# A change to a kernel

A Trainium2 kernel in raw Bass. Each change is traced through the code before it is run; then its result is given, and at the end why.

## The inputs

From the reference program:

~~~python
D_MODEL = 2048
BATCH = 1
SEQ = 256
DEPTH = 1
GMLP_CHUNK = 128
GMLP_GROUPS = 4
GMLP_GROUP_DIM = 128
GMLP_WIDTH = GMLP_GROUPS * GMLP_GROUP_DIM
DN_HEADS = 8
DN_HEAD_DIM = 128
DN_WIDTH = DN_HEADS * DN_HEAD_DIM
DN_CONV = 4
DN_CHUNK = 64
XA_HEADS = 4
XA_HEAD_DIM = 128
XA_WIDTH = XA_HEADS * XA_HEAD_DIM
N_MEM = 256
MIX_WIDTH = GMLP_WIDTH + DN_WIDTH + XA_WIDTH
EPS = 1e-6
SEG_WIDTHS = (GMLP_WIDTH, GMLP_WIDTH, GMLP_WIDTH,
              DN_WIDTH, DN_WIDTH, DN_WIDTH, DN_WIDTH, DN_HEADS, DN_HEADS,
              XA_WIDTH, XA_WIDTH)
IN_WIDTH = sum(SEG_WIDTHS)
SPLIT_POINTS = tuple(sum(SEG_WIDTHS[:i + 1]) for i in range(len(SEG_WIDTHS) - 1))
CHUNK = 64
Q_BLOCK = 2 * CHUNK
HEAD_DIM = 128
SB_HEADS = 8
FOX_HEADS = 8
SB_WIDTH = SB_HEADS * HEAD_DIM
FOX_WIDTH = FOX_HEADS * HEAD_DIM
IN_SPLITS = [SB_WIDTH, SB_WIDTH, SB_WIDTH,
             FOX_WIDTH, FOX_WIDTH, FOX_WIDTH,
             FOX_HEADS,
             D_MODEL, D_MODEL]
PEER_HEADS = 8
def setup_inputs(seed=0):
    out = dict(first_inputs(seed))
    for name, value in second_inputs(seed + 1).items():
        if name != "x":
            out[name + "_2"] = value
    return out
def setup_inputs(seed=0):
    import zlib
    import numpy as np
    out = dict(_drawn_inputs(seed))
    spreads = {}
    factors = {'mem_norm_g': 4.917,
     'norm_mix_gain_2': 2.681,
     'norm_final_gain_2': 7.358,
     'norm_ffn_gain_2': 4.768}
    for name, (base, spread) in spreads.items():
        noise = np.random.default_rng([zlib.crc32(name.encode()), seed]).standard_normal(out[name].shape)
        drawn = base * np.exp(spread * noise) if base else spread * noise
        out[name] = __import__('jax').numpy.asarray(drawn.astype(out[name].dtype))
    for name, factor in factors.items():
        out[name] = (out[name] * factor).astype(out[name].dtype)
    return out
~~~

## The kernel

This version passes the check below. Parts that the changes do not touch are left out, as marked.

~~~python
import concourse.bass as bass
from concourse import mybir
from concourse.alu_op_type import AluOpType as ALU
from contextlib import ExitStack
F32 = mybir.dt.float32
F32R = mybir.dt.float32r
U32 = mybir.dt.uint32
ACT = mybir.ActivationFunctionType
AX = mybir.AxisListType.X
P = 128
D = 2048
KT = D // P
S = 256
TT = S // P
EPS = 1e-6
SCALE = float(P) ** -0.5
NEG_INF = -1e30
DN_HEADS = 8
HEADS = 8
XA_HEADS = 4
GROUPS = 4
CHUNK = 64
CHUNKS = S // CHUNK
LEVELS = 6
TAPS = 4
TOPK = 16
RING = 4
HALF = KT // 2
KV_UNITS, IN_UNITS, OUT_UNITS, IN2_UNITS, BR_UNITS = 8, 52, KT, 80, KT // 2 * 2
EXPERT_CHUNKS = 8
CHUNK_UNITS = 2 * KT
U_KV = 0
U_IN = U_KV + KV_UNITS
U_OUT = U_IN + IN_UNITS
U_IN2 = U_OUT + OUT_UNITS
U_BR = U_IN2 + IN2_UNITS
U_OUT2 = U_BR + BR_UNITS
U_Q = U_OUT2 + OUT_UNITS
U_EXP = U_Q + OUT_UNITS
U_END = U_EXP + EXPERT_CHUNKS * CHUNK_UNITS
IDENT, ONES, TRI_LE, TRI_LT, TRI_GT, C64_LE, C64_GT, IOTA, LEVEL0 = range(9)
NCONST = LEVEL0 + LEVELS
G_MEM, G_LN, G_FINAL, G_MIX, G_FFN, G_OUT = range(6)
def shape_constants():
    import numpy as np
    a, b = np.arange(P)[:, None], np.arange(P)[None, :]
    same = (a // CHUNK) == (b // CHUNK)
    rows = [a == b, a >= 0 * b, a <= b, a < b, a > b, same & (a <= b), same & (a > b), 0 * a + b]
    for lev in range(LEVELS):
        s = 1 << lev
        rows.append((a // (2 * s) == b // (2 * s)) & (a // s < b // s))
    return np.ascontiguousarray(np.stack([(r + 0 * b).astype(np.float32) for r in rows], 1))
class Chain:
    def __init__(self, eng, sem):
        self.eng, self.sem, self.n, self.steps = eng, sem, 0, 0
    def __call__(self, ins):
        ins.then_inc(self.sem, 1)
        self.n = self.n + 1
        self.steps += 1
        self.eng.wait_ge(self.sem, self.n)
    def loop(self, start, end, per, body):
        base, s0 = self.n, self.steps
        with self.eng.Fori(start, end) as i:
            self.n = i * per + (base - start * per)
            body(i)
        assert self.steps - s0 == per, (self.steps - s0, per)
        self.n = base + (end - start) * per
def program(nc, ap, out, g_dram):
    ctx = ExitStack()
    with ctx:
        base = [16512]
        def at(name, shape, off, dt=F32):
            return nc.alloc_sbuf_tensor_at(name, shape, dt, offset=off)
        def take(nbytes):
            off = base[0]
            base[0] += (nbytes + 31) // 32 * 32
            assert base[0] <= 229344, base[0]
            return off
        def sem(name):
            return ctx.enter_context(nc.semaphore(name))
        K = 1024
# ... lines 82 to 84 left out
        X = at("X", [P, KT, S], take(16 * K))
        o_T = take(16 * K)
        T16 = at("T16", [P, KT, S], o_T)
        o_hi, o_lo = take(16 * K), take(16 * K)
        xhi = at("xhi", [P, KT, S], o_hi, F32R)
        xlo = at("xlo", [P, KT, S], o_lo, F32R)
        cst = at("cst", [P, NCONST, P], take(NCONST * 512))
        gains = at("gains", [P, 6, KT], take(6 * KT * 4))
# ... lines 93 to 97 left out
        A = lambda k: o_A + int(k * K)
        def c(n):
            return cst[:, n, :]
# ... lines 101 to 188 left out
        act_u = at("act_u", [P, 2, S], A(48))
        wt = at("wt", [P, 2, S], A(50))
        unit_ps = ctx.enter_context(nc.psum_tensor("unit_ps", [P, 2, 512], F32))
        ps = ctx.enter_context(nc.psum_tensor("ps", [P, 6, 512], F32))
        psf = ps[:, :, :].rearrange("p b n -> p (b n)")
        raw_in = [sem(f"raw_in{r}") for r in range(RING)]
        hi_ready, lo_ready, pe_half = sem("hi_ready"), sem("lo_ready"), sem("pe_half")
        evac = [sem("evac0"), sem("evac1")]
        v_chain, a_chain = sem("v_chain"), sem("a_chain")
        cst_in, mem_ld, x_ld, ws_ld, sk_ld, out_st = (sem(n) for n in ("cst_in", "mem_ld", "x_ld", "ws_ld", "sk_ld", "out_st"))
# ... lines 199 to 202 left out
        def sg(name):
            if name not in signals:
                signals[name] = sem(name)
            return signals[name]
        block = ctx.enter_context(nc.Block())
        @block.sync
        def _(sp):
# ... lines 210 to 217 left out
            sp.dma_start(X[:], ap["x"]).then_inc(x_ld, 16)
            def load(src, u0, i, j, at_unit=None):
                lead = i * 8 + (2 * (u0 + j) - 6)
                if not (isinstance(lead, int) and lead <= 0):
                    sp.wait_ge(lo_ready, lead)
                n = i * RING + j
                sp.dma_start(raw[:, j, :, :].rearrange("p k m -> p (k m)"),
                             src[bass.ds(n, 1)].rearrange("a p n -> p (a n)")).then_inc(raw_in[j], 16)
            def stream(src, n, u0, first=0):
                with sp.Fori(first, n // RING) as i:
                    for j in range(RING):
                        load(src, u0, i, j)
            for i in range(KV_UNITS // RING):
                for j in range(RING):
# ... lines 232 to 247 left out
        def _(pool):
            def lower(n):
                with pool.Fori(0, n) as i:
                    for j in range(RING):
                        for h in range(2):
                            s = (2 * j + h) % 4
                            pool.wait_ge(hi_ready, i * 8 + (2 * j + h + 1))
                            pool.tensor_tensor(wlo[:, s, :, :], raw[:, j, h * HALF:(h + 1) * HALF, :],
                                               whi[:, s, :, :].bitcast(F32), ALU.subtract).then_inc(lo_ready, 1)
            lower(U_END // RING)
        @block.scalar
        def _(act):
            step = Chain(act, a_chain)
            def conv_unit(i, u0, d):
                j = d % RING
                act.wait_ge(raw_in[j], i * 16 + 16 * ((u0 + d) // RING + 1))
                for h in range(2):
                    lead = i * 8 + (2 * (u0 + d) + h - 3)
                    if not (isinstance(i, int) and lead <= 0):
                        act.wait_ge(pe_half, lead)
                    act.activation(whi[:, (2 * j + h) % 4, :, :], raw[:, j, h * HALF:(h + 1) * HALF, :],
                                   ACT.Copy).then_inc(hi_ready, 1)
            def segment(u0, n, body=None, first=False, last=False):
                def run(i):
                    for j in range(RING):
                        conv_unit(i, u0, j + 1)
                        if body:
                            body(i, j, u0)
                if first:
                    run(0)
                with act.Fori(1 if first else 0, n // RING) as i:
                    run(i)
            def into(dst, func):
                def body(i, j, u0):
                    act.wait_ge(pe_half, i * 8 + (2 * (u0 + j) + 2))
                    act.activation(dst[:, bass.ds(i * RING + j, 1), :], unit_ps[:, j % 2:j % 2 + 1, 0:S], func
                                   ).then_inc(evac[j % 2], 1)
                return body
            def wait_units(u):
                act.wait_ge(evac[0], u // 2)
                act.wait_ge(evac[1], u // 2)
            def norm_squares(n, src):
                for q in range(4):
                    act.activation(T16[:, 4 * q:4 * q + 4, :], src[:, 4 * q:4 * q + 4, :], ACT.Square).then_inc(norm_sq, 1)
            def norm_root(n):
                act.wait_ge(norm_var, n + 1)
                act.activation(rstd[:], rstd[:], ACT.Sqrt).then_inc(norm_std, 1)
            def upper(ready, src=T16):
                for q in range(4):
                    act.wait_ge(*ready[q])
                    act.activation(xhi[:, 4 * q:4 * q + 4, :], src[:, 4 * q:4 * q + 4, :], ACT.Copy).then_inc(lin_hi, 1)
            act.wait_ge(mem_ld, 16)
            norm_squares(0, mem_in)
            conv_unit(0, 0, 0)
            norm_root(0)
            upper([(lin_src, q + 1) for q in range(4)])
            segment(U_KV, KV_UNITS, first=True)
            act.wait_ge(x_ld, 16)
            act.wait_ge(lin_lo, 4)
# ... lines 307 to 316 left out
            segment(U_IN + 24, 4, into(gv, ACT.Gelu_apprx_tanh))
            def silu_conv(i, j, u0):
                act.wait_ge(conv_y, i * 4 + (j + 1))
                act.activation(qkv[:, bass.ds(i * RING + j, 1), :], ycv[:, j % 2:j % 2 + 1, :], ACT.Silu
                               ).then_inc(conv_used, 1)
# ... lines 322 to 331 left out
            step(act.activation(tm8[:, 0, :], gb8[:, 0, :], ACT.Abs))
            step(act.activation(tm8[:, 0, :], tm8[:, 0, :], ACT.Exp, scale=-1.0))
            step(act.activation(tm8[:, 0, :], tm8[:, 0, :], ACT.Ln, bias=1.0))
            act.activation(small[0:8, 4:5], small[0:8, 1:2], ACT.Exp).then_inc(sg("softplus"), 1)
            act.activation(gb8[:, 1, :], psf[0:8, 256:512], ACT.Sigmoid).then_inc(sg("beta"), 1)
            for w in range(2):
                if w:
                    act.wait_ge(sg("qk_scaled"), w)
                else:
                    act.wait_ge(sg("sgu"), 1)
                act.activation(pt[:], qkv[:, 8 - 8 * w:16 - 8 * w, :].rearrange("p h (t n) -> p (h t) n", t=2), ACT.Square).then_inc(sg("qk_sq"), 1)
                act.wait_ge(sg("qk_var"), w + 1)
                act.activation(qt[:], qt[:], ACT.Sqrt).then_inc(sg("qk_std"), 1)
            act.wait_ge(sg("gcol_in"), 1)
            act.activation(ecol[:], gcol[:], ACT.Exp).then_inc(sg("ecol"), 1)
            act.wait_ge(sg("dec_arg"), 16)
            act.activation(expr[:].rearrange("p h n -> p (h n)"), psf[:, 1024:3072], ACT.Exp).then_inc(sg("exp_row"), 1)
            act.activation(dec[:], dec[:], ACT.Exp).then_inc(sg("dec_exp"), 1)
            with act.Fori(0, LEVELS) as lev:
                for g in range(4):
                    act.wait_ge(sg("inv_x"), lev * 4 + (g + 1))
                    act.activation(xt[:, 4 * g:4 * g + 4, :].rearrange("p a n -> p (a n)"), ps[:, 3 * (g % 2), :], ACT.Copy
                                   ).then_inc(sg("inv_xc"), 1)
            act.wait_ge(sg("kcd_mm"), 1)
            act.activation(kcd[:].rearrange("p a n -> p (a n)"), psf[:, 0:2048], ACT.Copy, scale=-1.0).then_inc(sg("kcd"), 1)
            act.wait_ge(sg("odn_full"), 1)
            act.activation(pt[:], odn[:].rearrange("p h (t n) -> p (h t) n", t=2), ACT.Square).then_inc(sg("odn_sq"), 1)
            act.wait_ge(sg("odn_var"), 1)
            act.activation(qt[:], qt[:], ACT.Sqrt).then_inc(sg("odn_std"), 1)
            upper([(sg("mixed_done"), 1)] * 4, mixed)
            segment(U_OUT, OUT_UNITS)
            wait_units(U_IN2)
            norm_squares(2, X)
            norm_root(2)
            act.wait_ge(sg("x2_done"), 1)
            norm_squares(3, X)
            norm_root(3)
            upper([(lin_src, 8 + q + 1) for q in range(4)])
            segment(U_IN2, 16, into(sga, ACT.Sigmoid))
            segment(U_IN2 + 16, 16, into(sgb, ACT.Sigmoid))
            segment(U_IN2 + 32, 48)
            act.wait_ge(sg("f_in"), 1)
            step(act.activation(ft8[:], f8[:], ACT.Abs))
            step(act.activation(ft8[:], ft8[:], ACT.Exp, scale=-1.0))
            act.activation(ft8[:], ft8[:], ACT.Ln, bias=1.0).then_inc(sg("f_ln"), 1)
            act.wait_ge(sg("sb_z"), 1)
            flat_a = za[:].rearrange("p h n -> p (h n)")
            flat_b = zb[:].rearrange("p h n -> p (h n)")
            step(act.activation(flat_a, psf[:, 0:3072], ACT.Abs))
            step(act.activation(flat_a, flat_a, ACT.Exp, scale=-1.0))
            act.activation(flat_a, flat_a, ACT.Ln, bias=1.0).then_inc(sg("sb_ln"), 1)
            act.wait_ge(sg("sb_arg"), 1)
            act.activation(flat_b, flat_b, ACT.Exp).then_inc(sg("sb_exp"), 1)
            act.wait_ge(sg("fx_max"), 1)
            for n in range(16):
                src = flat_a[:, n * P:(n + 1) * P] if n < 8 else flat_a[:, 1024 + (n - 8) * S:1024 + (n - 7) * S]
                act.activation(src, src, ACT.Exp, bias=nfx[:, n:n + 1], accum_out=rfx[:, n:n + 1]).then_inc(sg("fx_exp"), 1)
            upper([(sg("fx_done"), 1)] * 4)
            segment(U_BR, BR_UNITS)
            upper([(sg("merged"), KT // 2)] * 4, sga)
            segment(U_OUT2, OUT_UNITS)
            wait_units(U_Q)
            act.wait_ge(lin_lo, 4 * 5)
            norm_squares(4, X)
            norm_root(4)
            upper([(lin_src, 12 + q + 1) for q in range(4)])
            segment(U_Q, OUT_UNITS)
            for t in range(TT):
                act.wait_ge(sg("gate_arg"), t + 1)
                act.activation(gt[:], gt[:], ACT.Exp).then_inc(sg("gate_exp"), 1)
            def gather_pair(tg):
                for b in range(2):
                    if not isinstance(tg, int):
                        act.wait_ge(sg(f"gate_store{b}"), tg * 16)
                    for q in range(4):
                        act.wait_ge(sg("gate_mm"), tg * 32 + (16 * b + 4 * q + 4))
                        act.activation(gst[:, b, :, 4 * q:4 * q + 4].rearrange("p e t -> p t e"),
                                       ps[:, q, :].rearrange("p (t e) -> p t e", t=4), ACT.Copy).then_inc(sg("gate_out"), 1)
                    act.wait_ge(sg("gate_out"), tg * 8 + (4 * b + 4))
                    act.dma_start(g_dram[bass.ds(tg * 2 + b, 1)].rearrange("a p n -> p (a n)"),
                                  gst[:, b, :, :].rearrange("p e t -> p (e t)")).then_inc(sg(f"gate_store{b}"), 16)
            gather_pair(0)
            with act.Fori(1, 8) as tg:
                gather_pair(tg)
            for b in range(2):
                act.wait_ge(sg(f"gate_store{b}"), 8 * 16)
            def load_gates(e):
                act.dma_start(gch[:], g_dram[:, :, bass.ds(e * (KT * 16), KT * 16)].rearrange("g p n -> p g n")
                              ).then_inc(sg("gate_in"), 16)
            def up(e):
                with act.Fori(0, KT // RING) as i:
                    for j in range(RING):
                        u = e * CHUNK_UNITS + i * RING
                        conv_wait_and_split(u, j + 1)
                        act.wait_ge(pe_half, u * 2 + (2 * (U_EXP + j) + 2))
                        act.wait_ge(sg("hid"), e * KT + i * RING + max(j - 1, 0))
                        act.activation(act_u[:, j % 2, :], unit_ps[:, j % 2, 0:S], ACT.Gelu_apprx_tanh).then_inc(evac[j % 2], 1)
            def conv_wait_and_split(u, d):
                j = d % RING
                act.wait_ge(raw_in[j], u * 4 + 16 * ((U_EXP + d) // RING + 1))
                for h in range(2):
                    act.wait_ge(pe_half, u * 2 + (2 * (U_EXP + d) + h - 3))
                    act.activation(whi[:, (2 * j + h) % 4, :, :], raw[:, j, h * HALF:(h + 1) * HALF, :],
                                   ACT.Copy).then_inc(hi_ready, 1)
            def down(e, first, quads):
                with act.Fori(first, quads) as i:
                    for j in range(RING):
                        conv_wait_and_split(e * CHUNK_UNITS + i * RING + KT, j + 1)
            load_gates(0)
            with act.Fori(0, EXPERT_CHUNKS - 1) as e:
                up(e)
                down(e, 0, 1)
                act.wait_ge(sg("hid"), e * KT + KT)
                load_gates(e + 1)
                down(e, 1, KT // RING)
            up(EXPERT_CHUNKS - 1)
            down(EXPERT_CHUNKS - 1, 0, KT // RING - 1)
            for d in range(3):
                conv_wait_and_split((EXPERT_CHUNKS - 1) * CHUNK_UNITS + KT + KT - RING, d + 1)
            wait_units(U_END)
            norm_squares(5, X)
            norm_root(5)
            act.wait_ge(sg("result"), 1)
            act.dma_start(out, T16[:]).then_inc(out_st, 16)
            act.wait_ge(out_st, 16)
        @block.vector
        def _(dve):
            step = Chain(dve, v_chain)
            def norm(n, src, gain, dst, done=None):
                dve.wait_ge(norm_sum, n + 1)
                dve.tensor_scalar(rstd[:], psf[:, 0:S], 1.0 / D, EPS, ALU.mult, ALU.add).then_inc(norm_var, 1)
                dve.wait_ge(norm_std, n + 1)
                step(dve.reciprocal(rstd[:], rstd[:]))
                for k in range(KT):
                    ins = dve.scalar_tensor_tensor(dst[:, k, :], src[:, k, :], gains[:, gain, k:k + 1], rstd[:],
                                                   ALU.mult, ALU.mult)
                    if done is None and k % 4 == 3:
                        ins.then_inc(lin_src, 1)
                if done is not None:
                    ins.then_inc(done, 1)
            def lower(n, src=T16):
                for q in range(4):
                    dve.wait_ge(lin_hi, 4 * n + q + 1)
                    dve.tensor_tensor(xlo[:, 4 * q:4 * q + 4, :], src[:, 4 * q:4 * q + 4, :],
                                      xhi[:, 4 * q:4 * q + 4, :].bitcast(F32), ALU.subtract).then_inc(lin_lo, 1)
            def segment(u0, n, body):
                with dve.Fori(0, n // RING) as i:
                    for j in range(RING):
                        dve.wait_ge(pe_half, i * 8 + (2 * (u0 + j) + 2))
                        body(i, j).then_inc(evac[j % 2], 1)
            def blk(t, i, j):
                return t[:, bass.ds(i * RING + j, 1), :]
            def into(dst, scale=None):
                def body(i, j):
                    src = unit_ps[:, j % 2:j % 2 + 1, 0:S]
                    if scale is None:
                        return dve.tensor_copy(blk(dst, i, j), src)
                    return dve.tensor_scalar(blk(dst, i, j), src, scale, None, ALU.mult)
                return body
            def add_to_x(i, j):
                return dve.tensor_tensor(blk(X, i, j), unit_ps[:, j % 2:j % 2 + 1, 0:S], blk(X, i, j), ALU.add)
            dve.memset(stage[:], 0.0).then_inc(sg("stage_zero"), 1)
            dve.wait_ge(cst_in, 16 * 7)
            dve.wait_ge(mem_ld, 16)
            norm(0, mem_in, G_MEM, T16)
            lower(0)
            segment(U_KV, 4, into(mk))
            segment(U_KV + 4, 4, into(mvf))
            dve.wait_ge(evac[0], KV_UNITS // 2)
            dve.wait_ge(evac[1], KV_UNITS // 2)
            dve.wait_ge(x_ld, 16)
            dve.wait_ge(sg("mv_t"), 1)
            dve.tensor_copy(mvt[:].rearrange("p a h n -> p (a h n)"), psf[:, 1024:2048]).then_inc(sg("kv_done"), 1)
            norm(1, X, G_LN, T16)
            lower(1)
            segment(U_IN, 4, into(cq, SCALE))
            dve.wait_ge(sg("stage_zero"), 1)
            def conv(i):
                for j in range(RING):
                    s = stage[:, j % 2, :]
                    w = lambda k: cw[:, bass.ds(i * RING + j, 1), k:k + 1].rearrange("p a k -> p (a k)")
                    y = ycv[:, j % 2, :]
                    dve.wait_ge(pe_half, i * 8 + (2 * (U_IN + 28 + j) + 2))
                    dve.tensor_copy(s[:, TAPS - 1:], unit_ps[:, j % 2, 0:S]).then_inc(evac[j % 2], 1)
                    dve.wait_ge(evac[j % 2], i * 2 + ((U_IN + 28) // 2 + j // 2 + 1))
                    if j >= 2 or not isinstance(i, int):
                        dve.wait_ge(conv_used, i * 4 + (j - 1))
                    step(dve.tensor_scalar(y, s[:, 0:S], w(0), None, ALU.mult))
                    for k in range(1, TAPS):
                        ins = dve.scalar_tensor_tensor(y, s[:, k:k + S], w(k), y, ALU.mult, ALU.add)
                        if k < TAPS - 1:
                            step(ins)
                        else:
                            ins.then_inc(conv_y, 1)
            conv(0)
            step.loop(1, 6, 12, conv)
            sc4 = psf[:, 1024:3072].rearrange("p (n m) -> p n m", m=S)
            dve.wait_ge(sg("xa_scores"), 1)
            dve.tensor_reduce(nx[:, 0:8], sc4, AX, ALU.max, negate=True).then_inc(sg("xa_max"), 1)
            dve.wait_ge(sg("xa_exp"), 8)
            step(dve.reciprocal(rs[:, 0:8], rs[:, 0:8]))
            dve.tensor_tensor(xa_p[:], xa_p[:], rs[:, 0:8].unsqueeze(2).broadcast_to([P, 8, S]), ALU.mult).then_inc(sg("xa_norm"), 1)
            dve.wait_ge(sg("xa_pt_mm"), 1)
            dve.tensor_copy(xa_pt[:].rearrange("p h a n -> p (h a n)"), psf[:, 1024:3072]).then_inc(sg("xa_pt"), 1)
            dve.wait_ge(sg("xa_out"), 1)
            step(dve.tensor_tensor(mixed[:, 12:16, :].rearrange("p h n -> p (h n)"), psf[:, 0:1024],
                                   mixed[:, 12:16, :].rearrange("p h n -> p (h n)"), ALU.mult))
            dve.wait_ge(sg("ln_sum"), 1)
# ... lines 540 to 559 left out
            dve.wait_ge(sg("softplus"), 1)
            step(dve.scalar_tensor_tensor(gb8[:, 0, :], gb8[:, 0, :], 0.0, tm8[:, 0, :], ALU.max, ALU.add))
            dve.tensor_scalar(gb8[:, 0, :], gb8[:, 0, :], small[0:8, 4:5], -1.0, ALU.mult, ALU.mult).then_inc(sg("g_row"), 1)
            dve.wait_ge(sg("beta"), 1)
# ... lines 564 to 593 left out
            def cols(t):
                return t.rearrange("p a h -> p h a").unsqueeze(3).broadcast_to([P, 8, TT, P])
# ... lines 596 to 621 left out
            def level(lev):
                for g in range(4):
                    m = cst[:, bass.ds(lev + LEVEL0, 1), :].broadcast_to([P, 4, P])
                    dve.tensor_tensor(dec[:, 4 * g:4 * g + 4, :], at_[:, 4 * g:4 * g + 4, :], m, ALU.mult).then_inc(sg("inv_a"), 1)
                for g in range(4):
                    b = 3 * (g % 2)
                    pg, qg = (t[:, 4 * g:4 * g + 4, :].rearrange("p a n -> p (a n)") for t in (pt, qt))
                    dve.wait_ge(sg("inv_pq"), lev * 4 + (g + 1))
                    step(dve.tensor_tensor(pg, pg, ps[:, b + 1, :], ALU.subtract))
                    dve.tensor_tensor(qg, qg, ps[:, b + 2, :], ALU.subtract).then_inc(sg("inv_upd"), 1)
# ... lines 632 to 681 left out
            dve.wait_ge(sg("sb_ln"), 1)
            step(dve.scalar_tensor_tensor(fa, psf, 0.0, fa, ALU.max, ALU.add))
            step(dve.tensor_tensor(fb, psf, fa, ALU.subtract))
            d0 = lambda f: f[:, 0:2048].rearrange("p (h n) -> p h n", h=8)[:, :, 0:P]
# ... lines 686 to 699 left out
            l0 = lambda f: f[:, 0:1024].rearrange("p (h n) -> p h n", h=8)
            l1 = lambda f, x: f[:, 1024:3072].rearrange("p (h n) -> p h n", h=8)[:, :, x * P:(x + 1) * P]
            dve.wait_ge(sg("fx_logits"), 1)
            step(dve.scalar_tensor_tensor(l0(fa), later, NEG_INF, l0(psf), ALU.mult, ALU.add))
            step(dve.scalar_tensor_tensor(l1(fa, 1), later, NEG_INF, l1(psf, 1), ALU.mult, ALU.add))
            step(dve.tensor_copy(l1(fa, 0), l1(psf, 0)))
            step(dve.tensor_reduce(nfx[:, 0:8], l0(fa), AX, ALU.max, negate=True))
            dve.tensor_reduce(nfx[:, 8:16], fa[:, 1024:3072].rearrange("p (h n) -> p h n", h=8), AX, ALU.max, negate=True).then_inc(sg("fx_max"), 1)
            dve.wait_ge(sg("fx_exp"), 16)
            step(dve.reciprocal(rfx[:], rfx[:]))
            step(dve.tensor_tensor(l0(fa), l0(fa), rfx[:, 0:8].unsqueeze(2).broadcast_to([P, 8, P]), ALU.mult))
            f1 = fa[:, 1024:3072].rearrange("p (h n) -> p h n", h=8)
            dve.tensor_tensor(f1, f1, rfx[:, 8:16].unsqueeze(2).broadcast_to([P, 8, S]), ALU.mult).then_inc(sg("fx_p"), 1)
            dve.wait_ge(sg("fx_pt_mm"), 1)
            dve.tensor_copy(fb, psf).then_inc(sg("fx_pt"), 1)
            dve.wait_ge(sg("fx_vt_mm"), 1)
            dve.tensor_copy(vk, psf[:, 0:2048]).then_inc(sg("fx_vt"), 1)
            dve.wait_ge(sg("fx_out"), 1)
            dve.tensor_copy(T16[:, 8:16, :].rearrange("p h n -> p (h n)"), psf[:, 0:2048]).then_inc(sg("fx_done"), 1)
            lower(4)
            with dve.Fori(0, BR_UNITS // 2) as i:
                ga = sga[:, bass.ds(i * 2, 2), :].rearrange("p a n -> p (a n)")
                gb = sgb[:, bass.ds(i * 2, 2), :].rearrange("p a n -> p (a n)")
                dve.wait_ge(pe_half, i * 4 + (2 * U_BR + 2))
                dve.tensor_tensor(ga, unit_ps[:, 0, :], ga, ALU.mult).then_inc(evac[0], 1)
                dve.wait_ge(pe_half, i * 4 + (2 * U_BR + 4))
                dve.tensor_tensor(gb, unit_ps[:, 1, :], gb, ALU.mult).then_inc(evac[1], 1)
                dve.wait_ge(evac[1], i + (U_BR // 2 + 1))
                dve.tensor_tensor(ga, ga, gb, ALU.add).then_inc(sg("merged"), 1)
            lower(5, sga)
            segment(U_OUT2, OUT_UNITS, add_to_x)
            norm(4, X, G_FFN, T16)
            lower(6)
            dve.wait_ge(lin_lo, 28)
            segment(U_Q, OUT_UNITS, into(T16))
            def top16(vals, idx, src, work):
                step(dve.max(vals[:, 0:8], src))
                step(dve.max_index(idx[:, 0:8], vals[:, 0:8], src))
                step(dve.match_replace(work, vals[:, 0:8], src, -3.0e38))
                step(dve.max(vals[:, 8:16], work))
                step(dve.max_index(idx[:, 8:16], vals[:, 8:16], work))
            for t in range(TT):
                dve.wait_ge(sg("key_scores"), t + 1)
                dve.tensor_copy(sc[:].rearrange("p a n -> p (a n)"), psf[:, 0:2048]).then_inc(sg("key_out"), 1)
                dve.wait_ge(sg("key_out"), t + 1)
                for hp in range(16):
                    top16(v16[:, hp, :], i16[:, hp, :], sc[:, hp, :], sc2[:, hp, :])
                step(dve.tensor_copy(if16[:], i16[:]))
                v4_ = v16[:].rearrange("p (h two) k -> p h two k", two=2)
                i4_ = if16[:].rearrange("p (h two) k -> p h two k", two=2)
                for h in range(8):
                    step(dve.tensor_tensor(cand[:, h, :].rearrange("p (i j) -> p i j", i=TOPK),
                                           v4_[:, h, 0, :].unsqueeze(2).broadcast_to([P, TOPK, TOPK]),
                                           v4_[:, h, 1, :].unsqueeze(1).broadcast_to([P, TOPK, TOPK]), ALU.add))
                for h in range(8):
                    top16(ts[:, h, :], ti[:, h, :], cand[:, h, :], cand2[:, h, :])
                step(dve.tensor_scalar(th[:], ti[:], 4, None, ALU.logical_shift_right))
                step(dve.tensor_scalar(tl[:], ti[:], 15, None, ALU.bitwise_and))
                step(dve.tensor_copy(thf[:], th[:]))
                step(dve.tensor_copy(tlf[:], tl[:]))
                iota16 = cst[:, IOTA, 0:TOPK].unsqueeze(1).broadcast_to([P, P, TOPK])
                c3 = cand[:].rearrange("p h (k j) -> p (h k) j", j=TOPK)
                c4 = cand[:].rearrange("p h (k j) -> p h k j", j=TOPK)
                for half, (pos, dst) in enumerate(((thf, e1), (tlf, e2))):
                    step(dve.tensor_tensor(c3, iota16, pos[:].rearrange("p h k -> p (h k)").unsqueeze(2).broadcast_to([P, P, TOPK]), ALU.is_equal))
                    step(dve.tensor_tensor(c4, c4, i4_[:, :, half, :].unsqueeze(2).broadcast_to([P, 8, TOPK, TOPK]), ALU.mult))
                    step(dve.tensor_reduce(dst[:], c3, AX, ALU.add))
                dve.tensor_tensor(gt[:], ts[:], ts[:, :, 0:1].broadcast_to([P, 8, TOPK]), ALU.subtract).then_inc(sg("gate_arg"), 1)
                dve.wait_ge(sg("gate_exp"), t + 1)
                step(dve.tensor_reduce(gs[:], gt[:], AX, ALU.add))
                step(dve.reciprocal(gs[:], gs[:]))
                dve.tensor_tensor(gt[:], gt[:], gs[:].unsqueeze(2).broadcast_to([P, 8, TOPK]), ALU.mult).then_inc(sg("picks"), 1)
                dve.wait_ge(sg("picks_t"), t + 1)
                dve.tensor_copy(sel[:, :, t * P:(t + 1) * P], psf[:, 2048:2048 + 3 * P].rearrange("p (a n) -> p a n", a=3)).then_inc(sg("sel"), 1)
            dve.wait_ge(sg("sel"), 2)
            def onehots(q4):
                for b in range(4):
                    col = lambda a: sel[:, a, bass.ds(q4 * 4 + b, 1)]
                    if not isinstance(q4, int):
                        dve.wait_ge(sg("gate_mm"), q4 * 4 + (b - 3))
                    dve.tensor_scalar(oh1[:, b, :], c(IOTA), col(0), col(2), ALU.is_equal, ALU.mult).then_inc(sg("oh1"), 1)
                    dve.tensor_scalar(oh2[:, b, :], c(IOTA), col(1), None, ALU.is_equal).then_inc(sg("oh"), 1)
            onehots(0)
            with dve.Fori(1, S // 4) as q4:
                onehots(q4)
            def up(e):
                with dve.Fori(0, KT // RING) as i:
                    for j in range(RING):
                        dst = lambda t: t[:, bass.ds(i * RING + j, 1), :].rearrange("p a n -> p (a n)")
                        g = gch[:, :, bass.ds(i * RING + j, 1), :].rearrange("p g a n -> p g (a n)")
                        w = wt[:, j % 2, :]
                        dve.wait_ge(evac[j % 2], e * KT + i * 2 + (U_EXP // 2 + j // 2 + 1))
                        if j == 0:
                            dve.wait_ge(sg("gate_in"), e * 16 + 16)
                        dve.tensor_tensor(w.rearrange("p (g n) -> p g n", g=16), act_u[:, j % 2, :].rearrange("p (g n) -> p g n", g=16), g, ALU.mult).then_inc(sg("hid"), 1)
                        dve.wait_ge(sg("hid"), e * KT + i * RING + (j + 1))
                        dve.tensor_copy(dst(whid), w).then_inc(sg("hid_hi"), 1)
                        dve.wait_ge(sg("hid_hi"), e * KT + i * RING + (j + 1))
                        dve.tensor_tensor(dst(wlod), w, dst(whid).bitcast(F32), ALU.subtract).then_inc(sg("hid_lo"), 1)
            def down(e):
                with dve.Fori(0, KT // RING) as i:
                    for j in range(RING):
                        dve.wait_ge(pe_half, e * (2 * CHUNK_UNITS) + i * 8 + (2 * (U_EXP + KT + j) + 2))
                        add_to_x(i, j).then_inc(evac[j % 2], 1)
            with dve.Fori(0, EXPERT_CHUNKS) as e:
                up(e)
                down(e)
            norm(5, X, G_OUT, T16, sg("result"))
        @block.tensor
        def _(pe):
            def mm(o, lhsT, rhs, start=True, stop=True, **k):
                return nc.tensor.matmul(o, lhsT, rhs, start=start, stop=stop, **k)
            def unit_body(u, j, hi, lo, par, paired=False):
                s0 = (2 * j) % 4
                o = unit_ps[:, j % 2, :]
                pe.wait_ge(evac[j % 2], par)
                for h in range(2):
                    pe.wait_ge(lo_ready, u * 2 + (2 * j + h + 1))
                    for k in range(HALF):
                        if paired:
                            x = k + HALF * (j % 2)
                            oo, first, last = o[:, h * S:(h + 1) * S], k == 0, k == HALF - 1
                        else:
                            x = h * HALF + k
                            oo, first, last = o[:, 0:S], h == 0 and k == 0, h == 1 and k == HALF - 1
                        a, b = whi[:, s0 + h, k, :], wlo[:, s0 + h, k, :]
                        mm(oo, a, hi[:, x, :], start=first, stop=False)
                        mm(oo, a, lo[:, x, :], start=False, stop=False)
                        z = mm(oo, b, hi[:, x, :], start=False, stop=last)
                    z.then_inc(pe_half, 1)
            def segment(u0, n, paired=False):
                with pe.Fori(0, n // 2) as i:
                    for j in range(2):
                        unit_body(i * 2 + u0, j, xhi, xlo, i + u0 // 2, paired)
            def norm_sums(n):
                for k in range(KT):
                    pe.wait_ge(norm_sq, 4 * n + k // 4 + 1)
                    z = mm(psf[:, 0:S], ones, T16[:, k, :], k == 0, k == KT - 1)
                z.then_inc(norm_sum, 1)
            def tr(o, i, idn=None):
                return nc.tensor.transpose(o, i, ident if idn is None else idn)
            pe.wait_ge(cst_in, 16 * 7)
            norm_sums(0)
            pe.wait_ge(lin_lo, 4)
            segment(U_KV, KV_UNITS)
            pe.wait_ge(evac[0], KV_UNITS // 2)
            pe.wait_ge(evac[1], KV_UNITS // 2)
            for t in range(TT):
                for h in range(XA_HEADS):
                    z = tr(psf[:, 1024 + (t * 4 + h) * P:1024 + (t * 4 + h + 1) * P], mvf[:, h, t * P:(t + 1) * P])
            z.then_inc(sg("mv_t"), 1)
            norm_sums(1)
            pe.wait_ge(lin_lo, 8)
            segment(U_IN, IN_UNITS)
            pe.wait_ge(evac[0], (U_IN + IN_UNITS) // 2)
            pe.wait_ge(evac[1], (U_IN + IN_UNITS) // 2)
            pe.wait_ge(sg("kv_done"), 1)
            for h in range(XA_HEADS):
                for t in range(TT):
                    n = 2 * h + t
                    z = mm(psf[:, 1024 + n * S:1024 + (n + 1) * S], cq[:, h, t * P:(t + 1) * P], mk[:, h, :])
            z.then_inc(sg("xa_scores"), 1)
            pe.wait_ge(sg("xa_norm"), 1)
            for h in range(XA_HEADS):
                for m in range(TT):
                    for t in range(TT):
                        z = tr(psf[:, 1024 + (2 * h + m) * S + t * P:1024 + (2 * h + m) * S + (t + 1) * P],
                               xa_p[:, 2 * h + t, m * P:(m + 1) * P])
            z.then_inc(sg("xa_pt_mm"), 1)
            pe.wait_ge(sg("xa_pt"), 1)
            for h in range(XA_HEADS):
                for m in range(TT):
                    z = mm(psf[:, h * S:(h + 1) * S], mvt[:, m, h, :], xa_pt[:, h, m, :], m == 0, m == TT - 1)
            z.then_inc(sg("xa_out"), 1)
            for g in range(GROUPS):
                z = mm(psf[:, 1024:1024 + S], ones, gv[:, g, :], g == 0, g == GROUPS - 1)
            z.then_inc(sg("ln_sum"), 1)
            pe.wait_ge(sg("ln_sq"), 1)
            for g in range(GROUPS):
                z = mm(psf[:, 1536:1536 + S], ones, vsq[:, g, :], g == 0, g == GROUPS - 1)
            z.then_inc(sg("ln_sqsum"), 1)
            pe.wait_ge(sg("ln_out"), 1)
            for g in range(GROUPS):
                for t in range(TT):
                    z = tr(psf[:, (2 * g + t) * P:(2 * g + t + 1) * P], gv[:, g, t * P:(t + 1) * P])
            z.then_inc(sg("v_t"), 1)
            pe.wait_ge(sg("v_tc"), 1)
            pe.wait_ge(sg("ws_masked"), 1)
            for g in range(GROUPS):
                for t in range(TT):
                    o = psf[:, 1024 + (2 * g + t) * P:1024 + (2 * g + t + 1) * P]
                    mm(o, vt[:, g, t, :], wst[:, g, :], True, False)
                    z = mm(o, ones[0:1, :], bs_row[0:1, g * P:(g + 1) * P], False, True)
            z.then_inc(sg("sgu"), 1)
            for col, x in ((0, 0), (8, 1)):
                for k in range(KT):
                    for n, src in enumerate((xhi, xlo)):
                        z = mm(psf[0:8, x * S:(x + 1) * S], wab[:, k, col:col + 8], src[:, k, :].bitcast(F32),
                               k == 0 and n == 0, k == KT - 1 and n == 1)
            z.then_inc(sg("ab_mm"), 1)
            for w in range(2):
                pe.wait_ge(sg("qk_sq"), w + 1)
                for h in range(8):
                    z = mm(psf[:, 1024 + h * S:1024 + (h + 1) * S], ones, pt[:, 2 * h:2 * h + 2, :].rearrange("p a n -> p (a n)"))
                z.then_inc(sg("qk_ss"), 1)
            pe.wait_ge(sg("beta_kept"), 1)
            for t in range(TT):
                for x in range(2):
                    z = tr(psf[:, (2 * t + x) * 8:(2 * t + x + 1) * 8], gb8[:, x, t * P:(t + 1) * P], ident[0:8, 0:8])
            z.then_inc(sg("gb_t"), 1)
            pe.wait_ge(sg("gbt"), 1)
            for t in range(TT):
                mm(psf[0:8, 512 + t * P:512 + (t + 1) * P], gbt[:, t, 0, :], c(C64_LE))
            for t in range(TT):
                for x, m in enumerate((C64_LE, C64_GT)):
                    z = mm(psf[:, 768 + (2 * t + x) * 8:768 + (2 * t + x + 1) * 8], c(m), gbt[:, t, 0, :])
            z.then_inc(sg("gsum_mm"), 1)
            pe.wait_ge(sg("gcol_in"), 1)
            pe.wait_ge(sg("qk_scaled"), 2)
            for h in range(8):
                z = mm(psf[:, 1024 + h * S:1024 + (h + 1) * S], ident[0:8, h:h + 1].to_broadcast([8, P]), gc8[:, :])
            z.then_inc(sg("row_bc"), 1)
            pe.wait_ge(sg("dec_arg"), 16)
            pe.wait_ge(sg("exp_row"), 1)
            for n in range(16):
                z = tr(psf[:, 1024 + n * P:1024 + (n + 1) * P], qkv[:, 8 + n // 2, (n % 2) * P:(n % 2 + 1) * P])
            z.then_inc(sg("k_t"), 1)
# ... lines 927 to 944 left out
            def inv_x(lev, g):
                pe.wait_ge(sg("inv_a"), lev * 4 + 4)
                for n in range(4 * g, 4 * g + 4):
                    z = mm(ps[:, 3 * (g % 2), (n % 4) * P:(n % 4 + 1) * P], dec[:, n, :], pt[:, n, :])
                z.then_inc(sg("inv_x"), 1)
            def inv_pq(lev, g):
                pe.wait_ge(sg("inv_xc"), lev * 4 + (g + 1))
                for n in range(4 * g, 4 * g + 4):
                    mm(ps[:, 3 * (g % 2) + 1, (n % 4) * P:(n % 4 + 1) * P], qt[:, n, :], xt[:, n, :])
                for n in range(4 * g, 4 * g + 4):
                    z = mm(ps[:, 3 * (g % 2) + 2, (n % 4) * P:(n % 4 + 1) * P], xt[:, n, :], qt[:, n, :])
                z.then_inc(sg("inv_pq"), 1)
            with pe.Fori(0, LEVELS) as lev:
                inv_x(lev, 0)
                inv_x(lev, 1)
# ... lines 960 to 1004 left out
            def wait_units(u):
                pe.wait_ge(evac[0], u // 2)
                pe.wait_ge(evac[1], u // 2)
            wait_units(U_BR)
            for k in range(KT):
                for n, src in enumerate((xhi, xlo)):
                    z = mm(psf[0:8, 0:S], wab[:, k, 16:24], src[:, k, :].bitcast(F32), k == 0 and n == 0, k == KT - 1 and n == 1)
            z.then_inc(sg("f_mm"), 1)
            pe.wait_ge(sg("log_f"), 1)
# ... lines 1014 to 1021 left out
            def tile(t, n):
                return slice(n * P, (n + 1) * P)
            def values_by_token(v, done):
                for n in range(16):
                    z = tr(psf[:, n * P:(n + 1) * P], v[:, n // 2, (n % 2) * P:(n % 2 + 1) * P])
                z.then_inc(done, 1)
            def weighted_values(w, done):
                for h in range(HEADS):
                    mm(psf[:, h * S:(h + 1) * S], vtk[:, h, 0, :], w[:, h * S:(h + 1) * S], True, False)
                    z = mm(psf[:, h * S + P:(h + 1) * S], vtk[:, h, 1, :], w[:, 2048 + h * P:2048 + (h + 1) * P], False, True)
                z.then_inc(done, 1)
# ... lines 1033 to 1089 left out
            def gates(g16):
                for q in range(4):
                    if not isinstance(g16, int):
                        pe.wait_ge(sg("gate_out"), g16 * 4 + (q - 3))
                    for b in range(4):
                        pe.wait_ge(sg("oh"), g16 * 16 + (4 * q + b + 1))
                        mm(ps[:, q, b * P:(b + 1) * P], oh2[:, b, :], oh1[:, b, :]).then_inc(sg("gate_mm"), 1)
            pe.wait_ge(sg("sel"), 2)
            gates(0)
            with pe.Fori(1, S // 16) as g16:
                gates(g16)
            with pe.Fori(0, EXPERT_CHUNKS) as e:
                with pe.Fori(0, KT // 2) as i:
                    for j in range(2):
                        unit_body(e * CHUNK_UNITS + i * 2 + U_EXP, j, xhi, xlo, e * KT + i + U_EXP // 2)
                with pe.Fori(0, KT // 2) as i:
                    for j in range(2):
                        pe.wait_ge(sg("hid_lo"), e * KT + KT)
                        unit_body(e * CHUNK_UNITS + i * 2 + (U_EXP + KT), j, whid, wlod, e * KT + i + (U_EXP + KT) // 2)
            norm_sums(5)
def kernel(**inputs):
    import numpy as np
    import concourse.bacc as bacc
    from concourse.bass_utils import run_bass_kernel_spmd
    def units(w):
        k, n = w.shape
        return w.reshape(k // P, P, n // P, P).transpose(2, 1, 0, 3).reshape(n // P, P, k)
    def features(x):
        return x.T.reshape(KT, P, S).transpose(1, 0, 2)
    def column(v):
        return v.reshape(-1, P).T
# ... lines 1121 to 1158 left out
    ap = {k: nc.dram_tensor(f"in_{k}", v.shape, mybir.dt.from_np(v.dtype), kind="ExternalInput").ap() for k, v in arrays.items()}
    out = nc.dram_tensor("out", (P, KT, S), F32, kind="ExternalOutput").ap()
    g_dram = nc.dram_tensor("gates", (16, P, P * 16), F32, kind="Internal").ap()
# ... lines 1162 to 1166 left out
~~~

## The check

Each version is built for the chip and then run in the instruction-level simulator with its race detector on. The run must end, and the outputs must be finite and agree with the reference within bounds. A version can fail by a data race, a semaphore race, a deadlock, NaN or inf, wrong values, a read of memory that it has not written, or a refusal by the build. The simulator fills memory that was never written with NaN and refuses most reads of bytes that still belong to an earlier tile. The race detector takes semaphore waits and drains, with what follows from them, as order. Queue order serves between TensorE's matmuls and transposes, except in the row-tile case below; on another engine it does not order a compute instruction's write after an earlier compute instruction's read, whatever the distance. It also counts as data races, when nothing orders them, two engines on one PSUM bank and 32-partition quadrant, reads included; two matmuls from different row tiles of one tiling mode into one bank and quadrant; and two Pool instructions in which different Q7 cores both read or both write the same 16 partitions, the cores being counted from each operand's start partition. A wait on an engine's compute instruction covers its earlier compute instructions. Most reads of SBUF or PSUM bytes last written under another tensor's name are refused, padding included.

## Change 1, to the kernel above

~~~diff
--- before.py
+++ after.py
@@ -424,7 +424,7 @@
                         u = e * CHUNK_UNITS + i * RING
                         conv_wait_and_split(u, j + 1)
                         act.wait_ge(pe_half, u * 2 + (2 * (U_EXP + j) + 2))
-                        act.wait_ge(sg("hid"), e * KT + i * RING + max(j - 1, 0))
+                        act.wait_ge(sg("hid"), e * KT + i * RING + max(j, 1))
                         act.activation(act_u[:, j % 2, :], unit_ps[:, j % 2, 0:S], ACT.Gelu_apprx_tanh).then_inc(evac[j % 2], 1)
             def conv_wait_and_split(u, d):
                 j = d % RING
@@ -441,7 +441,7 @@
             with act.Fori(0, EXPERT_CHUNKS - 1) as e:
                 up(e)
                 down(e, 0, 1)
-                act.wait_ge(sg("hid"), e * KT + KT)
+                act.wait_ge(sg("hid"), e * KT + (KT + 1))
                 load_gates(e + 1)
                 down(e, 1, KT // RING)
             up(EXPERT_CHUNKS - 1)
@@ -792,7 +792,7 @@
                         if j == 0:
                             dve.wait_ge(sg("gate_in"), e * 16 + 16)
                         dve.tensor_tensor(w.rearrange("p (g n) -> p g n", g=16), act_u[:, j % 2, :].rearrange("p (g n) -> p g n", g=16), g, ALU.mult).then_inc(sg("hid"), 1)
-                        dve.wait_ge(sg("hid"), e * KT + i * RING + (j + 1))
+                        dve.wait_ge(sg("hid"), e * KT + i * RING + (j + 2))
                         dve.tensor_copy(dst(whid), w).then_inc(sg("hid_hi"), 1)
                         dve.wait_ge(sg("hid_hi"), e * KT + i * RING + (j + 1))
                         dve.tensor_tensor(dst(wlod), w, dst(whid).bitcast(F32), ALU.subtract).then_inc(sg("hid_lo"), 1)
@@ -801,6 +801,8 @@
                     for j in range(RING):
                         dve.wait_ge(pe_half, e * (2 * CHUNK_UNITS) + i * 8 + (2 * (U_EXP + KT + j) + 2))
                         add_to_x(i, j).then_inc(evac[j % 2], 1)
+            dve.wait_ge(sg("gate_mm"), S)
+            dve.memset(wt[:], 0.0).then_inc(sg("hid"), 1)
             with dve.Fori(0, EXPERT_CHUNKS) as e:
                 up(e)
                 down(e)
@@ -812,7 +814,8 @@
             def unit_body(u, j, hi, lo, par, paired=False):
                 s0 = (2 * j) % 4
                 o = unit_ps[:, j % 2, :]
-                pe.wait_ge(evac[j % 2], par)
+                if not (isinstance(par, int) and par == 0):
+                    pe.wait_ge(evac[j % 2], par)
                 for h in range(2):
                     pe.wait_ge(lo_ready, u * 2 + (2 * j + h + 1))
                     for k in range(HALF):
@@ -828,7 +831,10 @@
                         z = mm(oo, b, hi[:, x, :], start=False, stop=last)
                     z.then_inc(pe_half, 1)
             def segment(u0, n, paired=False):
-                with pe.Fori(0, n // 2) as i:
+                first = int(u0 == 0)
+                for j in range(2 * first):
+                    unit_body(0, j, xhi, xlo, 0)
+                with pe.Fori(first, n // 2) as i:
                     for j in range(2):
                         unit_body(i * 2 + u0, j, xhi, xlo, i + u0 // 2, paired)
             def norm_sums(n):
~~~

### Trace

1. Hunks in order.
- H1: ScalarE `up`, the `hid` wait before the Gelu into `act_u[:, j % 2, :]`: offset `max(j - 1, 0)` becomes `max(j, 1)`.
- H2: ScalarE `hid` wait before `load_gates(e + 1)` (DMA into `gch`): `e * KT + KT` becomes `e * KT + (KT + 1)`.
- H3: VectorE wait on `hid` before the copy into `whid`: `j + 1` becomes `j + 2`.
- H4: new VectorE `wait_ge(gate_mm, S)` and `memset(wt[:], 0.0)` with +1 on `hid`, before the expert loop.
- H5: TensorE `unit_body` skips the `evac` wait when `par` is the int 0.
- H6: TensorE `segment` peels its first trip when `u0 == 0`; this touches `unit_ps`, `lo_ready`, `pe_half`, `whi`, `wlo`.

2. New count of `hid`. The memset brings it to 1. Let n = e*16 + i*4 + j be the up-unit number, 0 to 127. The `tensor_tensor` into `w` of unit n then brings `hid` to n + 2. All increments come from VectorE, whose queue the Trainium skill, "PSUM — Partial Sum Buffer", states to be strict FIFO. The final value is 129.

3. H3. The wait is n + 2, exactly the count after this unit's multiply: n = 0 waits 2, n = 70 waits 72, n = 127 waits 129. Could another increment meet it? The memset is followed by the multiply of n = 0 with only the `evac[0]` and `gate_in` waits between. That `evac[0]` count (`U_EXP // 2 + 1`) comes from the Gelu of unit 0, which by H1 waits `hid >= 1`. So the memset's increment has landed before the multiply starts, and value 2 belongs to the multiply alone.

4. H1. The Gelu of unit n overwrites `act_u[:, n % 2]`, last read by the multiply of unit n − 2, whose count is n. Offsets for j = 0..3 are 1, 1, 2, 3.
- j = 1, 2, 3: the wait is n. Exact. For n = 1 the value 1 is the memset.
- j = 0: the wait is n + 1, the multiply of unit n − 1. This is stricter than needed, as the old offset 0 also was under the old count. For n = 0 the value 1 is the memset.

Does the stricter wait close a cycle? The multiply of unit n − 1 needs `evac[1]` from Gelu n − 1, earlier on ScalarE, and `gate_in` of the same chunk. For n = 16 the wait is 17, the multiply of unit 15, which VectorE issues in `up(0)` before its `down(0)`. For n = 124 the wait is 125, unit 123. Each producer precedes the waiter, so no cycle forms.

5. Can the memset be reached? `gate_mm` is incremented once per matmul in `gates`: 16 groups × 4 × 4 = 256 = S. The last group needs `oh` up to 256, which VectorE produces in `onehots` before the new wait, and `gate_out >= 15*4 + (q - 3)`, which ScalarE's `gather_pair` produces before `load_gates(0)` and `up(0)`. ScalarE waits on `hid` only afterwards. The value 256 is the final count, so one increment meets it.

6. The memset's bytes. `wt` sits at `A(50)`, 2 × 256 × 4 = 2048 bytes per partition; `act_u` at `A(48)` ends where it starts. An fp32 SBUF memset is a VectorE write of ordinary shape. Which earlier tensors share `A(50)` to `A(52)` is in lines 101 to 188, left out (partly left out: kernel). What the printed lines order before the memset:
- TensorE reads of `oh1`, `oh2`: covered by `gate_mm >= 256`, the last matmul of `gates`.
- VectorE's `onehots`, which read `sel`: the last matmul waited `oh >= 256`, the last of them, and a wait covers earlier instructions of that engine. All earlier VectorE work is therefore ordered.
- ScalarE's last copies into `gst` and the `gate_store` DMAs out of it: not ordered. TensorE's last waits on `gate_out` reach only 60 of 64.

Is `gst` under `wt`? `gst` is [P, 2, 128, 16] fp32, 16 KiB; its offset is not printed. In the old version the first write of `wt` followed `evac[0]` from ScalarE's `up(0)`, which came after `gate_store{b} >= 128`. The memset is earlier than that. A race arises only if `gst` covers `A(50)`; no printed line shows this. `gch`, loaded by `load_gates(0)`, is live together with `wt` in `up`, so the two are disjoint.

7. Neighbours of the memset. The next write of `wt[:, 0]` is the multiply of unit 0, ordered through memset → `hid >= 1` → Gelu 0 → `evac[0]` wait. `wt[:, 1]` is written by unit 1 after VectorE's own `hid >= 2`, which covers the memset. Every read of `wt` still follows a multiply that fills the whole slot, so the zeros never reach a result.

8. H2. The load into `gch` must follow the last read of chunk e, the multiply of unit 16e + 15, count 16e + 17. The wait is `e * KT + 17`: 17 for e = 0, 65 for e = 3, 113 for e = 6. Exact. The next increment needs `gate_in` from this very load, so it cannot arrive first. `hid_hi` and `hid_lo` keep their counts.

9. H5. `par` is an int only in the peeled calls; the `and` stops at `isinstance` for loop values. The waits removed are `evac[0] >= 0` and `evac[1] >= 0`, which any value meets. No engine has touched `unit_ps` before these units, so nothing is left unguarded.

10. H6. `U_KV = 0` gives `first = 1`; all other segments start at `U_IN = 8` or later and give `first = 0`, an empty `range(0)` and the old loop.
- Peeled `unit_body(0, 0)`: slots 0, 1, waits `lo_ready` 1, 2, bank `unit_ps[:, 0]`.
- Peeled `unit_body(0, 1)`: slots 2, 3, waits 3, 4, bank 1.
- `Fori(1, 4)`: u = 2, 4, 6 with `par` = 1, 2, 3; `lo_ready` waits 5–8, 9–12, 13–16.

`pe_half` reaches 4 after the peel and 16 at the end, as before. The KV call uses the default `paired=False`, matching the peeled calls. The `lin_lo >= 4` wait still precedes them, and `start` is set at h = 0, k = 0. The units computed are the same eight.

11. Weighing. The three `hid` waits are shifted by exactly the one added increment, with no cycle and no ambiguous value. The TensorE peel is equivalent to the old loop. The riskiest new access is the memset of `wt`: `dve.wait_ge(sg("gate_mm"), S)` closes it against TensorE and VectorE, and the `hid >= 1` wait before Gelu 0 closes it against the next write. The residual risk is an overlap of `wt` with `gst`, whose offset is left out; that would be a data race. The printed lines show no fault, so the version is expected to pass.

Verdict before the run: it passes the check (chance of passing: 66 in 100).

### Result

The version passed the check.

## Why change 1 passed

A near version failed with a data race:

~~~text
RaceCondition: Single-core race (core 0)
WRITE(wt_148) without proper synchronization with prior op READ(oh2_142) which is PE instruction #11066, but this WRITE is only synchronized with PE instructions through #11065.
Prior Instruction I-6270 :  PE Matmult wait:S[oh]>=R[PE_tmp_6267] out=[dt.float32@ps_set+1536:[[3072, 128], [1, 128]]] in=[dt.float32@oh1_141_set:[[512, 128], [1, 128]], dt.float32@oh2_142_set:[[512, 128], [1, 128]]] start_tensor_calc=True stop_tensor_calc=True tile_size=(128, 128) tile_position=(0, 0)  update:S[gate_mm]++1
Current Instruction I-4031 : DVE Memset out=[dt.float32@wt_148_set:[[512, 128], [1, 512]]] mode=Const constant=0  update:S[hid]++1
~~~

From that version to this one:

~~~diff
--- before.py
+++ after.py
@@ -802,4 +802,5 @@
                         dve.wait_ge(pe_half, e * (2 * CHUNK_UNITS) + i * 8 + (2 * (U_EXP + KT + j) + 2))
                         add_to_x(i, j).then_inc(evac[j % 2], 1)
+            dve.wait_ge(sg("gate_mm"), S)
             dve.memset(wt[:], 0.0).then_inc(sg("hid"), 1)
             with dve.Fori(0, EXPERT_CHUNKS) as e:
~~~

The place most at risk is the added `dve.memset(wt[:], 0.0)`. It is a new, earlier first write of `wt`, and the near version's message shows that `wt` shares bytes with `oh2`, which TensorE reads in `gates`. In the kernel before the change, the first write of `wt` came after the `evac` wait on the Gelu of unit 0, on ScalarE after `gather_pair` had waited `gate_mm` up to 7*32 + 16 + 12 + 4 = 256. The memset comes before that chain.

`dve.wait_ge(sg("gate_mm"), S)` restores the order: 16 × 4 × 4 = 256 matmuls, so 256 is the last. Without it the memset I-4031 raced I-6270, the matmul reading `oh2_142` at offset 0, slot b = 0. The last `onehots` trip (q4 = 63) waits `gate_mm` up to 252, so matmuls 253 to 256 stayed unordered; #11066, one past #11065, is number 253: its output at `ps_set+1536` is q = 3, b = 0, and 15*16 + 4*3 + 1 = 253. The rule, from the check and the message: a write after another engine's read needs a semaphore wait covering that read.

The `hid` waits absorb the one added increment: n + 2 after unit n's multiply, `e * KT + (KT + 1)` before `load_gates`. The chip was not run.

The trace in hindsight. Step 6 decided it: it listed the TensorE reads of `oh1`, `oh2` as closed by `gate_mm >= 256`, the very pair in the near version's message; step 5 counted 256 correctly. Step 6 rested on left-out offsets: it could not show that `wt` overlaps `oh2`, which the message now confirms. Its open doubt, `gst` under `wt` with TensorE's `gate_out` waits reaching 60 of 64, is settled for the check by the pass: no such race was reported. Step 9's claim that `unit_ps` was untouched earlier holds on the printed lines: the TensorE, ScalarE and VectorE code before the KV units is shown and touches PSUM only through `psf`.

To carry over. When an added memset or write moves the first write of a hand-placed SBUF tensor earlier, find the earlier tensors on those bytes and check that the writing engine waits for the final count of their readers on other engines. A ring wait that lags by one trip leaves the last trip's reads uncovered.
